# A change to a kernel

A Trainium2 kernel in raw Bass. Each change is traced through the code before it is run; then its result is given, and at the end why.

## The inputs

From the reference program:

~~~python
D_MODEL = 1024
BATCH = 1
SEQ = 512
DEPTH = 2
DEC_BATCH = 8
DEC_SEQ = 4
PAST_LEN = 2048
PAGE_SIZE = 128
HEAD_DIM = 64
N_Q_HEADS = 12
N_KV_HEADS = 4
GQA_GROUP = N_Q_HEADS // N_KV_HEADS
WINDOW = 128
Q_BLOCK = WINDOW
ROPE_THETA = 10000.0
CONV_CH = N_Q_HEADS * HEAD_DIM
CONV_W = 3
N_MEM = 256
N_X_HEADS = 4
X_DIM = N_X_HEADS * HEAD_DIM
D_FF = 4 * D_MODEL
N_MIXERS = 2
N_ATT_LAYERS = (DEPTH + 1) // 2
N_CONV_LAYERS = DEPTH // 2
ATT_IN = N_Q_HEADS * HEAD_DIM + 2 * N_KV_HEADS * HEAD_DIM + X_DIM
CONV_IN = 3 * CONV_CH + X_DIM
MIX_OUT = CONV_CH + X_DIM
EPS = 1e-6
NEG = -1e30
kernel_name = "hybrid_swa_sink_shortconv_memxattn_step"
_drawn_inputs = setup_inputs
def setup_inputs(seed: int = 0) -> dict:
    key = jax.random.key(seed)
    ks = jax.random.split(key, 24)
    f32 = jnp.float32
    def nrm(k, shape, scale=1.0):
        return jax.random.normal(k, shape, f32) * scale
    def gain(k, shape):
        return 1.0 + 0.05 * jax.random.normal(k, shape, f32)
    return {
        "x_prompt": nrm(ks[0], (BATCH, SEQ, D_MODEL)),
        "x_sample": nrm(ks[1], (DEC_BATCH, DEC_SEQ, D_MODEL)),
        "mem_prompt": nrm(ks[2], (BATCH, N_MEM, D_MODEL)),
        "cache_swa_k": nrm(ks[3], (N_ATT_LAYERS, DEC_BATCH, WINDOW, N_KV_HEADS, HEAD_DIM)),
        "cache_swa_v": nrm(ks[4], (N_ATT_LAYERS, DEC_BATCH, WINDOW, N_KV_HEADS, HEAD_DIM)),
        "state_conv": nrm(ks[5], (N_CONV_LAYERS, DEC_BATCH, CONV_W - 1, CONV_CH)),
        "cache_mem_k": nrm(ks[6], (DEPTH, DEC_BATCH, N_MEM, N_X_HEADS, HEAD_DIM)),
        "cache_mem_v": nrm(ks[7], (DEPTH, DEC_BATCH, N_MEM, N_X_HEADS, HEAD_DIM)),
        "norm_mix": gain(ks[8], (DEPTH, D_MODEL)),
        "w_in_att": nrm(ks[9], (N_ATT_LAYERS, D_MODEL, ATT_IN), D_MODEL ** -0.5),
        "q_norm_att": gain(ks[10], (N_ATT_LAYERS, HEAD_DIM)),
        "k_norm_att": gain(ks[11], (N_ATT_LAYERS, HEAD_DIM)),
        "sinks": nrm(ks[12], (N_ATT_LAYERS, N_Q_HEADS), 0.5),
        "w_in_conv": nrm(ks[13], (N_CONV_LAYERS, D_MODEL, CONV_IN), D_MODEL ** -0.5),
        "conv_w": nrm(ks[14], (N_CONV_LAYERS, CONV_W, CONV_CH), CONV_W ** -0.5),
        "norm_mem": gain(ks[15], (DEPTH, D_MODEL)),
        "w_mem_kv": nrm(ks[16], (DEPTH, D_MODEL, 2 * X_DIM), D_MODEL ** -0.5),
        "q_norm_x": gain(ks[17], (DEPTH, HEAD_DIM)),
        "k_norm_x": gain(ks[18], (DEPTH, HEAD_DIM)),
        "w_out": nrm(ks[19], (DEPTH, MIX_OUT, D_MODEL), MIX_OUT ** -0.5),
        "norm_mlp": gain(ks[20], (DEPTH, D_MODEL)),
        "w_up": nrm(ks[21], (DEPTH, D_MODEL, D_FF), D_MODEL ** -0.5),
        "w_down": nrm(ks[22], (DEPTH, D_FF, D_MODEL), D_FF ** -0.5),
    }
def setup_inputs(seed=0):
    import zlib
    import numpy as np
    out = dict(_drawn_inputs(seed))
    spreads = {}
    factors = {'q_norm_att': 5.609, 'sinks': 8.0, 'q_norm_x': 8.0}
    for name, (base, spread) in spreads.items():
        noise = np.random.default_rng([zlib.crc32(name.encode()), seed]).standard_normal(out[name].shape)
        drawn = base * np.exp(spread * noise) if base else spread * noise
        out[name] = __import__('jax').numpy.asarray(drawn.astype(out[name].dtype))
    for name, factor in factors.items():
        out[name] = (out[name] * factor).astype(out[name].dtype)
    return out
~~~

## The kernel

This version passes the check below. Parts that the changes do not touch are left out, as marked.

~~~python
from contextlib import ExitStack
import numpy as np
import concourse.bass as bass
from concourse import mybir
D = 1024
SEQ = 512
SB, ST = 8, 4
NS = SB * ST
NT = SEQ + NS
HALF = NT // 2
KC = D // 128
NMEM = 256
HD = 64
NQH, NKV, NXH = 12, 4, 4
GRP = NQH // NKV
CONVC = NQH * HD // 128
# ... lines 17 to 19 left out
QROW = 32
PAST = 2048
EPS = 1e-6
NEG = -1e30
SCALE = HD ** -0.5
DUO = 256
# ... lines 26 to 46 left out
def build_kernel(nc, xT, memT, wst, cst, rope, swakT, swav, xkT, xv, yT, o_kp, o_vp, o_cp, o_mk, o_mv,
# ... lines 48 to 51 left out
    def place(name, shape, dt=f32, at=None):
        size = int(np.prod(shape[1:])) * 4
        where = base[0] if at is None else at
        if at is None:
            base[0] += (size + 31) // 32 * 32
            assert base[0] <= nc.sbuf_usable_end, (name, base[0], nc.sbuf_usable_end)
        return nc.alloc_sbuf_tensor_at(name, shape, dt, offset=where), where
    X, _ = place("x_res", [128, KC, NT])
    act_hl, at_act = [], []
    for i in range(2):
        hi, where = place(f"act{i}_hi", [128, KC, NT], f32r)
        lo, _ = place(f"act{i}_lo", [128, KC, NT], f32r)
        act_hl.append((hi, lo))
# ... lines 65 to 70 stand in the diff
    at_s = at_v + 2 * (SEQ + 8) * 4
    sconv, _ = place("sconv", [128, CONVC, SB, ST + 2], at=at_s)
    oconv, _ = place("oconv", [128, CONVC, NT], at=at_s + CONVC * SB * (ST + 2) * 4)
    qpad1, _ = place("qpad1", [128, 2, SB, QROW], at=at_s + CONVC * (SB * (ST + 2) + NT) * 4)
    Zs = [z0, z1]
    NORM_TO = [0, 1, 1, 0]
    stage, _ = place("w_stage", [128, 2, KC, DUO])
    w_hi, at_whi = place("w_hi", [128, 2, KC, DUO], f32r)
    w_lo, at_wlo = place("w_lo", [128, 2, KC, DUO], f32r)
    wf_hl = [place(f"wf{i}", [128, 8, KC // 2, 128], f32r, at=w)[0] for i, w in enumerate((at_whi, at_wlo))]
    rstd, at_rstd = place("rstd", [128, NT])
    ptx, _ = place("ptx", [128, 2, 256], at=at_rstd)
    psq, at_psq = place("psq", [128, NT])
    pacc, _ = place("pacc", [128, NT])
    msq, at_msq = place("msq", [128, KC, NMEM])
    wsum, _ = place("w_sum", [128, 4, KC // 2, 128], at=at_msq)
    sm0, _ = place("sm0", [128, 6, 260], at=at_psq)
    sm2, _ = place("sm2", [128, 6, 260], at=at_psq + 6 * 260 * 4)
    sm = [sm0, sm1, sm2]
    tmp, at_tmp = place("tmp", [128, 6, NT])
    qs, _ = place("qs", [128, 2, SB, QROW], at=at_tmp)
# ... lines 92 to 97 stand in the diff
    nsink, _ = place("nsink", [128, 16])
    memk, _ = place("memk", [128, 2, 2, NMEM])
    memv, _ = place("memv", [128, 2, 2, NXH * HD])
    vp, at_vp = place("vp", [128, 4, NKV * HD])
    vn, _ = place("vn", [128, NKV * HD])
    xrows = [place(f"xrows{l}", [128, 2, NXH * HD], at=at_tmp + b * NT * 4)[0] for l, b in enumerate((4, 1))]
    ocross, _ = place("ocross", [128, 2, NT], at=at_vp)
    kt, at_kt = place("kt", [128, 2, SB, 132])
    memx, _ = place("memx", [128, KC, NMEM], at=at_kt)
    vb, at_vb = place("vb", [128, SB, NKV * HD])
    at_x2 = (at_vp + 31) // 32 * 32
    XF_SIZE = (KC // 2) * HALF * 4
    xf_hl = [[place(f"xf{l}_{i}", [128, 4, KC // 2, HALF], f32r, at=at_act[1 - l] + i * KC * NT * 4)[0] for i in range(2)]
             for l in range(2)]
    xf2_hl = [place(f"xf2_{i}", [128, 3, KC // 2, HALF], f32r, at=at_x2 + 3 * XF_SIZE * i)[0] for i in range(2)]
    kxs = [place(f"kx{i}", [128, 2, 4, NMEM], at=w)[0] for i, w in enumerate((at_kt, at_vb))]
    vxs = [place(f"vx{i}", [128, 2, 4, NXH * HD], at=w)[0] for i, w in enumerate((at_kt, at_vb))]
    pt, at_pt = place("pt", [128, 2, 2, 768])
    cs, _ = place("cs", [128, 2, NT], at=at_pt)
    st, _ = place("st", [128, 3, 3, 6])
    mst, _ = place("mst", [128, 4])
    kst, _ = place("kst", [128, 2, 3, NXH])
    tails, _ = place("tails", [128, CONVC, 2])
    stails, _ = place("stails", [128, CONVC, SB, 2])
    with ExitStack() as ctx:
        def sem(name):
            return ctx.enter_context(nc.semaphore(name))
        zps = [ctx.enter_context(nc.psum_tensor(f"zps{i}", [128, 2, 512], f32)) for i in range(2)]
        tps = ctx.enter_context(nc.psum_tensor("tps", [128, 2, 512], f32))
        ops = ctx.enter_context(nc.psum_tensor("ops", [128, 2, 512], f32))
        w_in = [sem(f"w_in{d}") for d in range(2)]
        w_his = [sem(f"w_his{d}") for d in range(2)]
        w_his_part, w_los_part, w_his_half, w_los_half = (sem(s) for s in ("w_his_part", "w_los_part", "w_his_half", "w_los_half"))
        zeroed, one_rdy = sem("zeroed"), sem("one_rdy")
        w_los = [sem(f"w_los{d}") for d in range(2)]
        z_full = [sem(f"z_full{s}") for s in range(2)]
        z_free = [sem(f"z_free{s}") for s in range(2)]
        ld = {n: sem("ld_" + n) for n in ("con", "con2", "mem0", "mem1", "mem2", "mem3", "w0", "w1", "w2", "w3", "x", "x1", "rope", "kt", "vb", "kx0", "kx1", "vx0", "vx1")}
        m_hi, m_sq, m_los = sem("m_hi"), sem("m_sq"), [sem(f"m_lo{l}") for l in range(2)]
        k_sq, k_ms, k_sd, k_r, k_n, k_t, mk_out = (sem(s) for s in ("k_sq", "k_ms", "k_sd", "k_r", "k_n", "k_t", "mk_out"))
        x0_sq, x0_add = sem("x0_sq"), sem("x0_add")
        a_his, a_los = sem("a_his"), sem("a_los")
# ... lines 140 to 145 stand in the diff
        u_sq, u_hi, u_lo = sem("u_sq"), sem("u_hi"), sem("u_lo")
        w_sum12, w_sum34, w_sum1, w_sum2 = sem("w_sum12"), sem("w_sum34"), sem("w_sum1"), sem("w_sum2")
        w_hi_a11, w_hi_s12, w_hi_s34 = (sem("w_hi_" + s) for s in ("a11", "s12", "s34"))
        w_lo_a11, w_lo_s12, w_lo_s34 = (sem("w_lo_" + s) for s in ("a11", "s12", "s34"))
        x_raw, x_his, x_los = sem("x_raw"), sem("x_his"), sem("x_los")
        x_sq, x_add = sem("x_sq"), sem("x_add")
        prod = {i: sem(f"prod_{i}") for i in (1, 2, 5, 6, 7)}
        t1_out, u2_out, u5_out = sem("t1_out"), sem("u2_out"), sem("u5_out")
        c11_out, c12_out, c22_out, h2_out, u_relu = (sem(s) for s in ("c11_out", "c12_out", "c22_out", "h2_out", "u_relu"))
        y_mul, u_sq2 = sem("y_mul"), sem("u_sq2")
        g_s, g_max, g_exp, g_r, g_p, g_pv, g_t, g_pt, g_o, g_ohi, g_olo = (
            sem("g_" + s) for s in ("s", "max", "exp", "r", "p", "pv", "t", "pt", "o", "ohi", "olo"))
        qp_rdy, kt_new = sem("qp_rdy"), sem("kt_new")
        c_o, c_tail, c_read, c_hi, c_lo = (sem("c_" + s) for s in ("o", "tail", "read", "hi", "lo"))
# ... lines 160 to 165 stand in the diff
        eps = eps_t[:, 0:1]
        def gain(norm, k):
            return con[:, C_G + 8 * norm + k:C_G + 8 * norm + k + 1]
        def hgain(i, a=0, b=128):
            return con[a:b, C_HG + i:C_HG + i + 1]
        def tap(j, c):
            return con[:, C_CW + 6 * j + c:C_CW + 6 * j + c + 1]
        def halves(ap2d):
            return ap2d.rearrange("p (h t) -> p h t", h=2)
        def zp(slot, n=HALF):
# ... lines 176 to 196 left out
        def bank_b(n):
            return zps[n % 2][:, 0, 0:HALF]
        def bank_c(n):
            return zps[n % 2][:, 1, 0:HALF]
        def bank_a(n):
            return ops[:, n % 2, 0:HALF]
        def half_tmp(buf, i):
            return tmp[:, buf, i * HALF:(i + 1) * HALF]
# ... lines 205 to 212 left out
        NORMS = [("att", 0, i) for i in range(8)]
        N_QX = [len(NORMS), len(NORMS) + 2]
# ... lines 215 to 225 left out
        def key_raw(tb):
            return tmp[:, 4, tb * 256:(tb + 1) * 256]
        def key_sq(tb):
            return tmp[:, tb, 0:256]
        def key_normed(tb):
            return tmp[:, 5, tb * 256:(tb + 1) * 256]
# ... lines 232 to 245 left out
        def first_sink(j):
            kind, a, b = GR[j]
            return {"swa": 6 * b, "ss": NQH}.get(kind)
# ... lines 249 to 333 left out
        def _(sp):
            for i in range(4):
                c = slice(2 * i, 2 * i + 2)
                sp.dma_start(memx[:, c, :], memT[:, c, :]).then_inc(ld[f"mem{i}"], 16)
                sp.dma_start(stage[:, 0, c], wst[0, :, c]).then_inc(ld[f"w{i}"] if i < 3 else w_in[0], 16)
            for h in range(2):
                c = slice(4 * h, 4 * h + 4)
                sp.dma_start(stage[:, 1, c], wst[1, :, c]).then_inc(w_in[1] if h else ld["w3"], 16)
            def swapped(r):
# ... lines 343 to 345 left out
                for to in range(0, 128, 32):
                    sp.dma_start(tmp[to:to + 32, 4 + r % 2, :], z0[to ^ 32:(to ^ 32) + 32, r, :]).then_inc(r_sw[r % 2], 16)
# ... lines 348 to 364 left out
            sp.wait_ge(ld["vb"], 16)
# ... lines 366 to 387 left out
        def _(pe):
            tfree, ofree = [None], [None]
            def take(cell):
                if cell[0] is not None:
                    pe.wait_ge(*cell[0])
            def panel(q, p, hi, lo, c0=0, c1=NT, ready=None, order=range(KC), between=None):
# ... lines 394 to 399 left out
                for j, k in enumerate(order):
                    if ready is not None:
                        pe.wait_ge(*ready(j))
                    for i, (w_, r_) in enumerate(((w_hi, hi), (w_hi, lo), (w_lo, hi))):
                        for h in range(parts):
                            mm = pe.matmul(zps[slot][:, h, 0:n], w_[:, d, k, w:w + 128],
                                           r_[:, k, c0 + h * n:c0 + (h + 1) * n],
                                           start=(j == 0 and i == 0), stop=(j == KC - 1 and i == 2))
                    if j == KC - 1:
                        mm.then_inc(z_full[slot], 1)
                    if between is not None:
                        between(j, mm)
            def colsum(n, cols):
# ... lines 413 to 415 left out
                    pe.wait_ge(x0_add, KC - 1)
                else:
                    pe.wait_ge(sq_acc, 1)
                take(tfree)
                parts = 2 if cols > 512 else 1
                w = cols // parts
                for h in range(parts):
                    mm = pe.matmul(tps[:, h, 0:w], ones, pacc[:, h * w:(h + 1) * w], start=True, stop=True)
# ... lines 424 to 429 stand in the diff
                    mm = pe.matmul(tps[:, h, 0:HALF], headones, tmp[:, n % 2, h * HALF:(h + 1) * HALF], start=True, stop=True)
                mm.then_inc(n_ms, 1)
                tfree[0] = (n_dev, n + 1)
            def memory_products(l, p, k):
                d, tb = p // 2, p % 2
                c = l * NMEM + tb * 128
                for i, (w_, r_) in enumerate(((w_hi, 0), (w_hi, 1), (w_lo, 0))):
                    mm = pe.matmul(zps[tb][:, d, 0:256], act_hl[1][r_][:, k, c:c + 128], w_[:, d, k, :],
                                   start=(k == 0 and i == 0), stop=(k == KC - 1 and i == 2))
                if k == KC - 1:
                    mm.then_inc(z_full[tb], 1)
# ... lines 441 to 465 left out
            def memory_sums():
                pe.wait_ge(one_rdy, 1)
                pe.wait_ge(m_sq, KC)
                for tb in range(2):
                    for k in range(KC):
                        mm = pe.matmul(tps[:, tb, 0:1], msq[:, k, tb * 128:(tb + 1) * 128], one[:, :],
                                       start=(k == 0), stop=(k == KC - 1))
                mm.then_inc(s_full, 1)
                tfree[0] = (s_sd, 1)
            def turn_keys(m):
# ... lines 476 to 479 left out
                for c in range(2):
                    mm = pe.transpose(ops[:, tb, c * 128:(c + 1) * 128], key_normed(tb)[:, c * 128:(c + 1) * 128], ident)
                mm.then_inc(k_t, 1)
                ofree[0] = (mk_out, m + 1)
            def turn_v(c):
                taken(pe, Q_ATT + 2, 2 + c)
                take(ofree)
                for t in range(4):
                    pe.transpose(ops[:, 0, t * 128:(t + 1) * 128], z0[:, 10 + c, t * 128:(t + 1) * 128], ident)
                pe.transpose(ops[0:NS, 1, 0:128], z0[:, 10 + c, SEQ:NT], ident).then_inc(v_t, 1)
                ofree[0] = (v_out, 1 + c)
            def score_pair(j, p):
                kind, a, b = GR[j]
                n = PAIR0[j] + p - PAIR0[1]
                if j == 0 and p == 0:
                    take(ofree)
                    ofree[0] = (g_max, PAIR0[1])
# ... lines 497 to 500 left out
                if j >= G_L1 and p == 0:
                    take(tfree)
                if kind == "swa":
# ... lines 504 to 506 left out
                    for hf in range(2):
                        r = slice(64 * hf, 64 * hf + 64)
                        mm = pe.matmul(score_cols(j, p, hf), z0[r, 2 + b * 3 + p, a * 128:(a + 1) * 128],
                                       z0[r, b, max(a - 1, 0) * 128:(a + 1) * 128], start=True, stop=True)
                if kind == "xp":
                    pe.wait_ge(n_out, N_QX[a] + 2)
                    pe.wait_ge(mk_out, 4)
                    for hf in range(2):
                        r, t = slice(64 * hf, 64 * hf + 64), b % 2 * 2 + p
                        mm = pe.matmul(score_cols(j, p, hf), Zs[a][r, (8 if a == 0 else 0) + b // 2, t * 128:(t + 1) * 128],
                                       memk[r, a, b // 2, :], start=True, stop=True)
                if kind == "ss":
                    pe.wait_ge(kt_new, 2)
                    pe.wait_ge(qp_rdy, 1)
                    for hf in range(2):
                        for i in range(4):
                            mm = pe.matmul(score_cols(j, p, hf)[32 * i:32 * i + 32, :], qs[:, p, 4 * hf + i, :],
                                           kt[:, p, 4 * hf + i, :], start=True, stop=True)
                if kind == "sx":
                    pe.wait_ge(qp_rdy, 2 + a)
                    for hb in range(2):
                        pe.wait_ge(ld[f"kx{hb}"], 16 * (a + 1))
                        for hp in range(2):
                            for i in range(4):
                                mm = pe.matmul(score_cols(j, p, hb)[32 * i:32 * i + 32, :], (qpad0, qpad1)[a][:, hp, 4 * hb + i, :],
                                               kxs[hb][:, hp, i, :], start=(hp == 0), stop=(hp == 1))
                mm.then_inc(g_s, 1)
                if j >= G_L1:
                    tfree[0] = (g_max, PAIR0[j] + p + 1)
            def turn_pair(j, p):
# ... lines 537 to 548 left out
                bank = tps[:, n % 2]
                for i in range(2):
                    u = 2 * p + i
                    for t in range(width(j) // 128):
                        mm = pe.transpose(bank[:, t * 256 + i * 128:t * 256 + (i + 1) * 128], sm[slot(j)][:, u, t * 128:(t + 1) * 128], ident)
                    if GR[j][0] == "ss":
                        mm = pe.transpose(bank[0:NS, 256 + i * 128:256 + (i + 1) * 128], sm[slot(j)][:, u, 160:192], ident)
                mm.then_inc(g_t, 1)
                tfree[0] = (g_pt, n + 1)
            def values(j):
# ... lines 559 to 575 left out
                for i, t in enumerate(tiles):
                    for hf in range(2):
                        h = 2 * hp + hf
                        v = vp[:, t, h * 64:(h + 1) * 64] if kind == "swa" else memv[:, a, t, h * 64:(h + 1) * 64]
                        mm = pe.matmul(ops[64 * hf:64 * hf + 64, hp, half * 256:half * 256 + n], v,
# ... lines 581 to 587 left out
            def values_ss():
# ... lines 589 to 591 left out
                for hp in range(2):
                    for hb in range(2):
# ... lines 594 to 596 left out
                        for i in range(4):
                            at = c + QROW * i
                            mm = pe.matmul(ops[32 * i:32 * i + 32, 0, c:c + 128], pts[:, 0, at:at + QROW],
                                           vb[:, 4 * hb + i, hp * 128:(hp + 1) * 128], start=False, stop=True, skip_group_check=True)
                mm.then_inc(g_o, 1)
            def turn_sample_rows():
# ... lines 603 to 606 left out
                for hp in range(2):
                    for hb in range(2):
                        c = hp * 256 + hb * 128
                        mm = pe.transpose(ops[:, 1, c:c + 128], xrows[0][:, hp, hb * 128:(hb + 1) * 128], ident)
                mm.then_inc(g_o, 1)
            def values_sx(l):
# ... lines 613 to 617 left out
                for hb in range(2):
                    pe.wait_ge(ld[f"vx{hb}"], 16 * (l + 1))
                    for i in range(4):
                        s_ = 4 * hb + i
                        for t in range(2):
                            mm = pe.matmul(ops[32 * i:32 * i + 32, 1 - l, hb * 256:(hb + 1) * 256],
                                           probs[:, t, s_ * QROW:(s_ + 1) * QROW], vxs[hb][:, t, i, :], start=(t == 0), stop=(t == 1))
                mm.then_inc(g_o, 1)
            def turn_rows(l):
# ... lines 627 to 630 left out
                for hb in range(2):
                    for c in range(2):
                        mm = pe.transpose(ops[:, l, c * 256 + hb * 128:c * 256 + (hb + 1) * 128], xrows[l][:, hb, c * 128:(c + 1) * 128], ident)
                mm.then_inc(g_o, 1)
# ... lines 635 to 651 left out
            def panel_by_halves(q, p, hi, lo):
                d, slot, w = p // 2, p % 2, (p % 2) * 128
                pe.wait_ge(z_free[slot], q * 2 + p // 2)
                for h in range(2):
                    for k in range(KC):
                        for i, (w_, r_) in enumerate(((w_hi, hi), (w_hi, lo), (w_lo, hi))):
                            mm = pe.matmul(zps[slot][:, h, 0:HALF], w_[:, d, k, w:w + 128], r_[:, k, h * HALF:(h + 1) * HALF],
                                           start=(k == 0 and i == 0), stop=(k == KC - 1 and i == 2))
                    mm.then_inc((z_half, z_full[slot])[h], 1)
            def product(i, bank, l, begin, fresh, done, n=0):
                fw, fx = PRODUCTS[i]
                fw = fw[n % 2] if i == 1 else fw
                for a in range(KC // 2):
                    if fresh:
                        pe.wait_ge(x_los, 24 * l + 6 * a + X_STEP[i])
                    for j, (pw, px) in enumerate(((0, 0), (0, 1), (1, 0))):
                        mm = pe.matmul(bank, wf_hl[pw][:, fw, a, :], x_form(l, px, fx, a)[:, 0, :], start=(begin and a == 0 and j == 0),
                                       stop=(a == KC // 2 - 1 and j == 2), skip_group_check=True)
                mm.then_inc(done, 1)
# ... lines 671 to 739 left out
                memory_panel(l, p)
            pe.wait_ge(ld["con2"], 16)
            turn_keys(0)
            turn_keys(1)
            memory_panel(1, 3)
            for i in range(12):
                panel(Q_ATT + i // 4, i % 4, *act_hl[0], ready=normed(0) if i == 0 else None,
# ... lines 747 to 754 stand in the diff
                if i == 11:
                    turn_v(0)
            attention_0()
            out_proj(Q_OUT0, 0, lambda k: (g_olo, O0_READY[k]), range(KC))
            mlp(Q_MLP0, 0, 3)
            def chunk_read(k, mm):
                if k < EARLY:
                    mm.then_inc(c_read, 1)
            for i in range(20):
# ... lines 764 to 769 left out
                if i in (1, 2):
                    headsum(N_QX[1] + i - 1)
# ... lines 772 to 784 left out
        def _(dve):
# ... lines 786 to 790 left out
            def split_lo(q, d):
                dve.wait_ge(w_his[d], q + 1)
                dve.tensor_tensor(w_lo[:, d], stage[:, d], w_hi[:, d].bitcast(f32), ALU.subtract).then_inc(w_los[d], 1)
# ... lines 794 to 796 left out
            def lo_s12(u):
                dve.wait_ge(w_hi_s12, u + 1)
                dve.tensor_tensor(w_form(1, W_S1, 2), wsum[:, 0:2], w_form(0, W_S1, 2).bitcast(f32), ALU.subtract).then_inc(w_lo_s12, 1)
# ... lines 800 to 816 left out
            def lo_s34(u):
                dve.wait_ge(w_hi_s34, u + 1)
                dve.tensor_tensor(w_form(1, W_S3, 2), wsum[:, 2:4], w_form(0, W_S3, 2).bitcast(f32), ALU.subtract).then_inc(w_lo_s34, 1)
            def lo_a11(u, n):
                dve.wait_ge(w_hi_a11, u + 1)
                dve.tensor_tensor(w_form(1, W_A11[n % 2])[:, 0], w_block(n % 2, 0, 0), w_form(0, W_A11[n % 2])[:, 0].bitcast(f32),
                                  ALU.subtract).then_inc(w_lo_a11, 1)
            def lo_a12_a22(q, n):
# ... lines 825 to 827 left out
                dve.tensor_tensor(w_form(1, W_A12, 2), src, w_form(0, W_A12, 2).bitcast(f32), ALU.subtract).then_inc(w_los[d], 1)
            def take_scaled(q, p, out, cols=NT):
                full(dve, q, p)
                if cols > 512:
                    ins = dve.tensor_tensor(halves(out), zp(p % 2), halves(rstd[:, :]), ALU.mult)
                else:
                    ins = dve.tensor_tensor(out, zps[p % 2][:, 0, 0:cols], rstd[:, 0:cols], ALU.mult)
                ins.then_inc(z_free[p % 2], 1)
            def inv_rms(n, cols):
                dve.wait_ge(s_sd, n)
                dve.reciprocal(rstd[:, 0:cols], tmp[:, 2, 0:cols]).then_inc(s_rstd, 1)
                dve.wait_ge(s_rstd, n)
            def head_norm(n):
                kind, l, i = NORMS[n]
# ... lines 842 to 848 stand in the diff
                if n != N_QX[0] + 1:
                    head_norm_out(n)
            def head_norm_out(n):
# ... lines 852 to 857 stand in the diff
                dve.tensor_tensor(z, z, cs[:, 0, :], ALU.mult)
                link(dve.tensor_tensor(other, other, cs[:, 1, :], ALU.mult))
                dve.tensor_tensor(z, z, other, ALU.add).then_inc(r_last, 1)
            def key_sums(m):
                dve.wait_ge(k_sq, m + 1)
                dve.tensor_reduce(kst[:, m % 2, 0, :], by_head(key_sq(m % 2)), mybir.AxisListType.X, ALU.add).then_inc(k_ms, 1)
            def key_norm(m):
                dve.wait_ge(k_sd, m + 1)
# ... lines 866 to 869 left out
                dve.tensor_tensor(by_head(key_normed(m % 2)), by_head(key_raw(m % 2)),
                                  kst[:, m % 2, 2, :].unsqueeze(2).broadcast_to([128, NXH, HD]), ALU.mult).then_inc(k_n, 1)
# ... lines 872 to 876 left out
            def norm_lo(n, k, norm):
                dve.wait_ge(a_his, 4 * n + k + 1)
                hi, lo = act_hl[NORM_TO[n]]
                dve.scalar_tensor_tensor(out=lo[:, k, :], in0=X[:, k, :], scalar=gain(norm, k),
                                         in1=hi[:, k, :].bitcast(f32), op0=ALU.mult, op1=ALU.subtract).then_inc(a_los, 1)
            def residual(q, m):
# ... lines 883 to 885 left out
                dve.tensor_tensor(halves(X[:, m, :]), zp(p % 2), halves(X[:, m, :]), ALU.add).then_inc(z_free[p % 2], 1)
            def scaled_residual(q, m):
                p = m % 4
                full(dve, q + m // 4, p)
                dve.tensor_tensor(halves(tmp[:, 0, :]), zp(p % 2), halves(rstd[:, :]), ALU.mult).then_inc(y_mul, 1)
                return p
            def max_pair(j, p):
# ... lines 893 to 903 left out
                for hf in range(2):
# ... lines 905 to 912 left out
                    ins = dve.tensor_tensor_reduce(out=sm[b][:, u, 0:w], in0=score_cols(j, p, hf), in1=mask, scale=-SCALE, scalar=first,
# ... lines 914 to 919 left out
            def scale(j):
                at, w = slot(j), width(j)
                if any(scaled_by(j, u) == "dve" for u in range(2 * pairs(j))):
                    dve.wait_ge(g_r, j + 1)
                for u in range(2 * pairs(j)):
                    if scaled_by(j, u) == "dve":
                        dve.tensor_scalar(sm[at][:, u, 0:w], sm[at][:, u, 0:w], st[:, at, 2, u:u + 1], None, ALU.mult).then_inc(g_pv, 1)
            def product_lo(n):
# ... lines 928 to 931 left out
                for dst, src in product_parts(n):
                    ins = dve.tensor_tensor(dst(lo, 0), src, dst(hi, 0).bitcast(f32), ALU.subtract)
                ins.then_inc(g_olo, 1)
            def attention_0():
                for j in range(1, G_L1 + 4):
                    if j == 2:
                        head_norm_out(N_QX[0] + 1)
# ... lines 939 to 952 left out
            def raw_even(l, norm, a):
# ... lines 954 to 957 left out
                dve.scalar_tensor_tensor(out=x_tmp(a, T_D5), in0=x[:, 0:HALF], scalar=gain(norm, 2 * a), in1=x_tmp(a, T_Y),
                                         op0=ALU.mult, op1=ALU.subtract).then_inc(x_raw, 1)
            def raw_odd(l, norm, a):
                x0, x1, g0, g1 = X[:, 2 * a, :], X[:, 2 * a + 1, :], gain(norm, 2 * a), gain(norm, 2 * a + 1)
                dve.scalar_tensor_tensor(out=x_tmp(a, T_D7), in0=x1[:, HALF:NT], scalar=g1, in1=x_tmp(a, T_Y),
                                         op0=ALU.mult, op1=ALU.subtract).then_inc(x_raw, 1)
# ... lines 964 to 967 left out
                dve.scalar_tensor_tensor(out=x_tmp(a, T_T4), in0=x1[:, 0:HALF], scalar=g1, in1=x_tmp(a, T_D6),
                                         op0=ALU.mult, op1=ALU.subtract).then_inc(x_raw, 1)
            def form_lo(l, norm, a, step):
# ... lines 971 to 978 left out
                dve.scalar_tensor_tensor(out=x_form(l, 1, f, a, n), in0=src, scalar=by, in1=x_form(l, 0, f, a, n).bitcast(f32),
                                         op0=ALU.mult, op1=ALU.subtract).then_inc(x_los, 1)
# ... lines 981 to 1032 left out
            def mean_square(n):
                dve.wait_ge(s_full, n)
                dve.tensor_scalar(halves(tmp[:, 0, :]), tps[:, :, 0:HALF], 1.0 / D, EPS, ALU.mult, ALU.add).then_inc(s_sd, 1)
                dve.wait_ge(s_sd, n)
                dve.reciprocal(rstd[:, :], tmp[:, 0, :]).then_inc(s_rstd, 1)
                dve.wait_ge(s_rstd, n)
            def last_residual(q, m, y0):
                p = m % 4
                for h in range(2):
# ... lines 1042 to 1046 left out
                    dve.tensor_tensor(tmp[:, 0, c], zps[p % 2][:, h, 0:HALF], rstd[:, c], ALU.mult).then_inc(y_mul, 1)
                    dve.wait_ge(y_mul, y0 + (m + 1 + h))
                    dve.tensor_tensor(X[:, m, c], tmp[:, 0, c], X[:, m, c], ALU.add).then_inc(y_half, 1)
            def mlp_group(q, l, u0, y0, stat=None, then=None, more=True, last=False):
# ... lines 1051 to 1083 left out
                for m in range(8):
# ... lines 1085 to 1098 left out
                    dve.tensor_tensor(X[:, m, :], tmp[:, 0, :], X[:, m, :], ALU.add).then_inc(z_free[p % 2], 1)
# ... lines 1100 to 1108 left out
            def memory_lo(l, k):
                cols = slice(l * NMEM, (l + 1) * NMEM)
                dve.wait_ge(m_hi, KC * l + k + 1)
                dve.scalar_tensor_tensor(out=act_hl[1][1][:, k, cols], in0=memx[:, k, :], scalar=gain(4 + l, k),
                                         in1=act_hl[1][0][:, k, cols].bitcast(f32), op0=ALU.mult,
                                         op1=ALU.subtract).then_inc(m_los[l], 1)
            dve.wait_ge(ld["con"], 16)
            for i in range(4):
                c = slice(2 * i, 2 * i + 2)
                dve.wait_ge(ld[f"mem{i}"], 16)
# ... lines 1119 to 1124 left out
                dve.tensor_tensor(w_lo[:, 0, c], stage[:, 0, c], w_hi[:, 0, c].bitcast(f32), ALU.subtract).then_inc(
                    w_los_part if i < 3 else w_los[0], 1)
            def split_lo_halves(q, d):
                for half, made, n, done in ((0, w_his_half, q + 1, w_los_half), (1, w_his[d], q + 1, w_los[d])):
                    c = slice(half * 4, half * 4 + 4)
                    dve.wait_ge(made, n)
                    dve.tensor_tensor(w_lo[:, d, c], stage[:, d, c], w_hi[:, d, c].bitcast(f32), ALU.subtract).then_inc(done, 1)
            split_lo_halves(0, 1)
            link(dve.tensor_scalar(hgain_n[:, :], con[:, C_HG:C_HG + 4], -0.5 / HD, None, ALU.mult))
# ... lines 1134 to 1159 left out
            dve.wait_ge(ld["con2"], 16)
            for i in range(12):
                q, p = Q_ATT + i // 4, i % 4
                if i == 0:
                    inv_rms(2, NT)
                if i == 11:
                    rotate_last()
                take_scaled(q, p, z0[:, i, :])
                if 0 < i < 10:
                    split_next(q, p)
# ... lines 1170 to 1177 stand in the diff
            mlp(Q_MLP0, 0, 3, (2, 1))
            def mixer_lo(n):
                c = O1_ORDER[n]
                dve.wait_ge(c_hi, n + 1)
                src = oconv[:, c, :] if c < 6 else ocross[:, c - 6, :]
                dve.tensor_tensor(act_hl[1][1][:, c, :], src, act_hl[1][0][:, c, :].bitcast(f32), ALU.subtract).then_inc(c_lo, 1)
            for i in range(20):
                q, p = Q_CONV + i // 4, i % 4
# ... lines 1186 to 1193 left out
                else:
# ... lines 1195 to 1197 left out
                    take_scaled(q, p, tmp[:, 4 if what != 1 else 5, :])
                    taken(dve, q, p)
                    if what == 1:
# ... lines 1201 to 1207 left out
                        dve.tensor_tensor(v[:, 2:SEQ + 2], tmp[:, 4, 0:SEQ], tmp[:, 5, 0:SEQ], ALU.mult)
                        link(dve.tensor_tensor(sconv[:, c, :, 2:ST + 2], by_b(tmp[:, 4, SEQ:NT]), by_b(tmp[:, 5, SEQ:NT]), ALU.mult))
                        y, ys = tmp[:, 0, 0:SEQ], by_b(tmp[:, 0, SEQ:NT])
# ... lines 1211 to 1218 left out
                    if what == 2:
                        dve.tensor_tensor(oconv[:, c, :], tmp[:, 4, :], tmp[:, 0, :], ALU.mult).then_inc(c_o, 1)
                if i in (1, 2):
                    head_norm(N_QX[1] + i - 1)
# ... lines 1223 to 1235 left out
        def _(act):
            sd_free = [None]
            def copy(out, in_, **kw):
                return act.activation(out, in_, ACT.Copy, **kw)
            def split_hi(q, d, first=False):
# ... lines 1241 to 1243 left out
                copy(w_hi[:, d], stage[:, d]).then_inc(w_his[d], 1)
# ... lines 1245 to 1247 left out
            def root(src, dst, mean_of, sem_in, n, sem_out, free):
                act.wait_ge(sem_in, n)
                if sd_free[0]:
                    act.wait_ge(*sd_free[0])
                act.activation(dst, src, ACT.Sqrt, bias=eps, scale=1.0 / mean_of).then_inc(sem_out, 1)
                sd_free[0] = free
            def root_tokens(n, cols):
                src, dst = tps[:, :, 0:HALF], halves(tmp[:, 2, :])
                root(src, dst, D, s_full, n, s_sd, (s_rstd, n))
# ... lines 1257 to 1263 stand in the diff
            def square(n):
                taken(act, *norm_panel(n))
# ... lines 1266 to 1271 stand in the diff
                b, w = slot(j), width(j) + (first_sink(j) is not None)
                act.wait_ge(g_max, PAIR0[j] + p + 1)
                for hf in range(2):
                    u = unit(j, p, hf)
                    ins = act.activation(sm[b][:, u, 0:w], sm[b][:, u, 0:w], ACT.Exp, bias=st[:, b, 0, u:u + 1],
                                         scale=-1.0, accum_out=st[:, b, 1, u:u + 1])
                if p == pairs(j) - 1:
                    ins.then_inc(g_exp, 1)
            def probs_out(j, p):
                kind, n = GR[j][0], PAIR0[j] + p
                act.wait_ge(g_t, n + 1)
                c = slice(256 * p, 256 * p + 256)
                bank = tps[:, n % 2].rearrange("p (t c) -> p t c", t=2)
                if kind == "ss":
                    copy(pts[:, 0, c], bank[:, 0])
                    ins = copy(pts[0:NS, 1, c], bank[0:NS, 1])
                elif j == J_SX[0]:
                    ins = copy(ptx[:, :, :], bank)
                elif width(j) == 128:
                    ins = copy(pt[:, j % 2, 0, c], bank[:, 0])
                else:
                    ins = copy(pt[:, j % 2, :, c], bank)
                ins.then_inc(g_pt, 1)
            def product_out(n):
# ... lines 1296 to 1298 left out
                if n == P_SS:
                    copy(xrows[0][:, :, :], ops[:, 0, :].rearrange("p (b n) -> p b n", b=2)).then_inc(g_ohi, 1)
                    return
                if n in P_ROWS:
                    l = P_ROWS.index(n)
                    copy(xrows[l][:, :, :], ops[:, 1 - l, :].rearrange("p (b n) -> p b n", b=2)).then_inc(g_ohi, 1)
                    return
                for dst, src in product_parts(n):
                    ins = copy(dst(act_hl[0][0], 0) if n < P_L0 else dst(ocross, 6), src)
                ins.then_inc(g_ohi, 1)
            def turned_v(c):
                act.wait_ge(v_t, 1 + c)
                copy(vp[:, :, c * 128:(c + 1) * 128], ops[:, 0, :].rearrange("p (t d) -> p t d", t=4))
                copy(vn[0:NS, c * 128:(c + 1) * 128], ops[0:NS, 1, 0:128]).then_inc(v_out, 1)
# ... lines 1313 to 1324 left out
            def form_hi(l, norm, a, step):
# ... lines 1326 to 1330 left out
                f, n, src, by = {1: (X_B11, 1, X[:, 2 * a, 0:HALF].unsqueeze(1), gain(norm, 2 * a)),
# ... lines 1332 to 1336 left out
                copy(x_form(l, 0, f, a, n), src, scale=by).then_inc(x_his, 1)
# ... lines 1338 to 1358 left out
            def hi_s12(q, u, n):
# ... lines 1360 to 1365 left out
                copy(w_form(0, W_S1, 2), wsum[:, 0:2]).then_inc(w_hi_s12, 1)
            def hi_s34(q, u, n):
# ... lines 1368 to 1372 left out
                copy(w_form(0, W_S3, 2), wsum[:, 2:4]).then_inc(w_hi_s34, 1)
            def hi_a11(q, u, n):
# ... lines 1375 to 1379 left out
                copy(w_form(0, W_A11[n % 2])[:, 0], w_block(n % 2, 0, 0)).then_inc(w_hi_a11, 1)
            def hi_a12_a22(q, u, n):
# ... lines 1382 to 1386 left out
                copy(w_form(0, W_A12, 2), src).then_inc(w_his[d], 1)
            def copy_t1(u, n, early):
# ... lines 1389 to 1391 left out
                copy(t1_buf(n), bank_b(n)).then_inc(t1_out, 1)
            def copy_u5(u, n, early):
# ... lines 1394 to 1396 left out
                copy(u5_buf, bank_c(n)).then_inc(u5_out, 1)
            def copy_u2(q, u, n):
# ... lines 1399 to 1403 left out
                copy(u2_buf(n), bank_b(n)).then_inc(u2_out, 1)
            def squared_1(q, u, h, n, early):
# ... lines 1406 to 1408 left out
                act.activation(tmp[:, 3, :], tmp[:, 0, :], ACT.Relu).then_inc(u_relu, 1)
# ... lines 1410 to 1426 left out
            def mlp_group(q, l, u0, early=False, stat=False, then=None, last=False, more=True):
                for n in range(4):
# ... lines 1429 to 1455 left out
                    else:
# ... lines 1457 to 1459 left out
                        copy(w_hi[:, 0], stage[:, 0]).then_inc(w_his[0], 1)
# ... lines 1461 to 1496 left out
            def memory_hi(l, k):
                copy(act_hl[1][0][:, k, l * NMEM:(l + 1) * NMEM], memx[:, k, :], scale=gain(4 + l, k)).then_inc(m_hi, 1)
            act.dma_start(con[:, 0:C_IDENT], cst[:, 0:C_IDENT]).then_inc(ld["con"], 16)
            def take_memory(l, p):
# ... lines 1501 to 1503 left out
                if p >= 2:
                    copy(memv[:, l, tb, :], zps[tb][:, p // 2, 0:256], scale=mst[:, 2 + tb:3 + tb]).then_inc(z_free[tb], 1)
# ... lines 1506 to 1508 left out
                copy(key_raw(tb), zps[tb][:, p // 2, 0:256], scale=mst[:, 2 + tb:3 + tb]).then_inc(z_free[tb], 1)
# ... lines 1510 to 1513 left out
            def root_keys(m):
                act.wait_ge(k_ms, m + 1)
                act.activation(kst[:, m % 2, 1, :], kst[:, m % 2, 0, :], ACT.Sqrt, bias=eps, scale=1.0 / HD).then_inc(k_sd, 1)
            def keys_out(m):
                l, tb = m // 2, m % 2
                act.wait_ge(k_t, m + 1)
                copy(memk[:, l, :, tb * 128:(tb + 1) * 128], ops[:, tb, 0:256].rearrange("p (c n) -> p c n", c=2),
                     scale=hgain(4 + l)).then_inc(mk_out, 1)
# ... lines 1522 to 1527 left out
            act.wait_ge(ld["con"], 16)
            for i in range(4):
                c = slice(2 * i, 2 * i + 2)
                act.wait_ge(ld[f"mem{i}"], 16)
                for k in (2 * i, 2 * i + 1):
                    memory_hi(0, k)
                if i < 3:
                    act.wait_ge(ld[f"w{i}"], 16)
                else:
                    act.wait_ge(w_in[0], 16)
                copy(w_hi[:, 0, c], stage[:, 0, c]).then_inc(w_his_part if i < 3 else w_his[0], 1)
                for k in (2 * i, 2 * i + 1):
                    act.activation(msq[:, k, :], memx[:, k, :], ACT.Square).then_inc(m_sq, 1)
            act.wait_ge(ld["w3"], 16)
            copy(w_hi[:, 1, 0:4], stage[:, 1, 0:4]).then_inc(w_his_half, 1)
            act.wait_ge(w_in[1], 16)
            copy(w_hi[:, 1, 4:8], stage[:, 1, 4:8]).then_inc(w_his[1], 1)
            act.dma_start(X[:, 0:4, :], xT[:, 0:4, :]).then_inc(ld["x"], 16)
            for k in range(KC):
                memory_hi(1, k)
            root(tps[:, :, 0:1], mst[:, 0:2].unsqueeze(2), D, s_full, 1, s_sd, (s_rstd, 1))
            act.wait_ge(w_in[0], 32)
            act.wait_ge(z_full[1], 1)
            copy(w_hi[:, 0, 0:4], stage[:, 0, 0:4]).then_inc(w_his_half, 1)
            act.dma_start(con[:, C_IDENT:C_N], cst[:, C_IDENT:C_N]).then_inc(ld["con2"], 16)
            act.dma_start(X[:, 4:8, :], xT[:, 4:8, :]).then_inc(ld["x1"], 16)
            take_memory(0, 0)
            take_memory(0, 1)
            copy(w_hi[:, 0, 4:8], stage[:, 0, 4:8]).then_inc(w_his[0], 1)
            square_key(0, 0)
            square_key(0, 1)
            act.wait_ge(ld["x"], 16)
# ... lines 1560 to 1575 left out
            act.wait_ge(ld["x1"], 16)
            for k in range(4, KC):
                norm_hi(0, k, 0)
            take_memory(1, 3)
            for k in range(3, KC):
                square_x0(k)
            split_hi(2, 1)
            keys_out(0)
            keys_out(1)
            root_keys(2)
            root_keys(3)
            for i in range(12):
                if i:
                    split_next(Q_ATT + i // 4, i % 4)
                if i in (2, 3):
                    keys_out(i)
                if i == 0:
                    act.dma_start(cs[:, :, :], rope).then_inc(ld["rope"], 16)
# ... lines 1594 to 1601 stand in the diff
                if i == 11:
                    turned_v(0)
            attention_0()
            act.wait_ge(kp_out, 16)
            act.wait_ge(vn_out, 32)
            act.wait_ge(win_out, 32)
            out_proj(Q_OUT0, 0, 2)
            mlp(Q_MLP0, 0, (2, 1), False)
            def mixer_hi(n):
# ... lines 1611 to 1615 left out
                copy(act_hl[1][0][:, c, :], oconv[:, c, :] if c < 6 else ocross[:, c - 6, :]).then_inc(c_hi, 1)
            for i in range(20):
# ... lines 1618 to 1623 left out
                if i < 2:
                    square(N_QX[1] + i)
                if i in (1, 2):
                    root_heads(N_QX[1] + i - 1)
# ... lines 1628 to 1647 left out
        def _(pool):
# ... lines 1649 to 1668 left out
            def spread_queries(src, dst):
                for h in range(4):
                    r = slice(64 * (h % 2), 64 * (h % 2) + 64)
# ... lines 1672 to 1674 left out
            def scale(j):
                kind, a, b = GR[j]
                at, w = slot(j), width(j)
                pool.wait_ge(g_r, j + 1)
                for u in range(2 * pairs(j)):
                    if scaled_by(j, u) == "dve":
                        continue
                    ins = pool.tensor_scalar(sm[at][:, u, 0:w], sm[at][:, u, 0:w], st[:, at, 2, u:u + 1], None, ALU.mult)
# ... lines 1683 to 1692 left out
            pool.memset(eps_t[:, :], EPS).then_inc(zeroed, 1)
# ... lines 1694 to 1699 left out
            pool.dma_start(kt[:, :, :, 0:128], swakT).then_inc(ld["kt"], 16)
            pool.dma_start(vb[:, :, :], swav).then_inc(ld["vb"], 16)
            pool.wait_ge(ld["rope"], 16)
# ... lines 1703 to 1708 left out
            pool.wait_ge(n_ms, N_QX[0] + 2)
            pool.memset(qs[:, :, :, :], 0.0)
            link(pool.memset(qpad0[:, :, :, :], 0.0))
            pool.wait_ge(ld["kt"], 16)
# ... lines 1713 to 1716 left out
            for c in range(6):
                if c == 5:
                    pool.wait_ge(r_last, 1)
                for hf in range(2):
                    r, at = slice(64 * hf, 64 * hf + 64), (hf * GRP + c % GRP) * ST
# ... lines 1722 to 1725 left out
            for j in range(G_L1):
                scale(j)
                if j == J_SS:
                    pool.wait_ge(g_p, scaled(j, pairs(j) - 1)[0])
                    pool.wait_ge(n_out, N_QX[0] + 2)
                    spread_queries(lambda hp: z0[:, 8 + hp, :], qpad0)
                    pool.wait_ge(qp_rdy, 2)
                if j == J_SS + 2:
                    pool.wait_ge(win_out, 32)
                    pool.wait_ge(g_s, PAIR0[J_SS + 1])
                    pool.dma_start(kxs[0][:, :, :, :], xkT[0, 0]).then_inc(ld["kx0"], 16)
                    pool.wait_ge(g_o, P_SS + 1)
                    pool.dma_start(kxs[1][:, :, :, :], xkT[0, 1]).then_inc(ld["kx1"], 16)
# ... lines 1739 to 1858 left out
~~~

## The check

Each version is built for the chip and then run in the instruction-level simulator with its race detector on. The run must end, and the outputs must be finite and agree with the reference within bounds. A version can fail by a data race, a semaphore race, a deadlock, NaN or inf, wrong values, a read of memory that it has not written, or a refusal by the build. The simulator fills memory that was never written with NaN and refuses most reads of bytes that still belong to an earlier tile.

## Change 1, to the kernel above

~~~diff
--- before.py
+++ after.py
@@ -65,6 +65,8 @@
         at_act.append(where)
     z0, _ = place("z0", [128, 12, NT], at=at_act[1])
     sm1, _ = place("sm1", [128, 6, 260], at=at_act[1] + 12 * NT * 4)
+    sq_hi, _ = place("sq_hi", [128, 2, NT], f32r, at=at_act[1] + 12 * NT * 4)
+    sq_lo, _ = place("sq_lo", [128, 2, NT], f32r, at=at_act[1] + 14 * NT * 4)
     z1, _ = place("z1", [128, 2, NT], at=at_act[0])
     at_v = at_act[0] + 2 * NT * 4
     vconv, _ = place("vconv", [128, 2, SEQ + 8], at=at_v)
@@ -92,6 +94,7 @@
     qpad0, _ = place("qpad0", [128, 2, SB, QROW], at=at_tmp + 2 * SB * QROW * 4)
     pts, _ = place("pts", [128, 2, 4 * 128], at=at_tmp + 4 * SB * QROW * 4)
     con, _ = place("con", [128, C_N])
+    head_r, _ = place("head_r", [128, 128], f32r)
     hgain_n, _ = place("hgain_n", [128, 4])
     one, _ = place("one", [128, 1])
     eps_t, _ = place("eps_t", [128, 1])
@@ -140,6 +143,7 @@
         sq_acc, pool_ch = sem("sq_acc"), sem("pool_chain")
         s_full, s_sd, s_rstd = sem("s_full"), sem("s_sd"), sem("s_rstd")
         n_sq, n_ms, n_inv, n_inv2, n_dev, n_out = (sem("n_" + s) for s in ("sq", "ms", "inv", "inv2", "dev", "out"))
+        h_rdy, n_hi, n_lo = sem("h_rdy"), sem("n_hi"), sem("n_lo")
         r_sw, r_out, r_last = [sem(f"r_sw{i}") for i in range(2)], sem("r_out"), sem("r_last")
         v_t, v_out = sem("v_t"), sem("v_out")
         ch = sem("dve_chain")
@@ -160,6 +164,10 @@
         b_out, kp_out, win_out, vn_out, stored = (sem(s) for s in ("b_out", "kp_out", "win_out", "vn_out", "stored"))
         z_half, y_half = sem("z_half"), sem("y_half")
         y_out, st_rdy = sem("y_out"), sem("st_rdy")
+        def sums_at(i):
+            return {8: (6, 7), 9: (8,), 10: (9,)}.get(i, (i - 2,) if 2 <= i < 8 else ())
+        def sums_bank(n):
+            return ops if n % 2 and n < N_QX[0] else tps
         ident = con[:, C_IDENT:C_IDENT + 128]
         ones = con[:, C_ONES:C_ONES + 128]
         headones = con[:, C_HEAD:C_HEAD + 128]
@@ -424,6 +432,18 @@
                 mm.then_inc(s_full, 1)
                 tfree[0] = (s_sd, n)
             def headsum(n):
+                if n < N_QX[1]:
+                    pe.wait_ge(h_rdy, 1)
+                    pe.wait_ge(n_lo, n + 1)
+                    free, bank = (ofree, ops) if n % 2 and n < N_QX[0] else (tfree, tps)
+                    take(free)
+                    for h in range(2):
+                        c = slice(h * HALF, (h + 1) * HALF)
+                        pe.matmul(bank[:, h, 0:HALF], head_r[:, :], sq_hi[:, n % 2, c], start=True, stop=False)
+                        mm = pe.matmul(bank[:, h, 0:HALF], head_r[:, :], sq_lo[:, n % 2, c], start=False, stop=True)
+                    mm.then_inc(n_ms, 1)
+                    free[0] = (n_dev, n + 1)
+                    return
                 pe.wait_ge(n_sq, n + 1)
                 take(tfree)
                 for h in range(2):
@@ -747,8 +767,8 @@
                       between=(lambda k, mm: colsum(2, NT) if k == 1 else None) if i == 1 else None)
                 if i in (2, 3):
                     turn_keys(i)
-                if 1 <= i <= 10:
-                    headsum(i - 1)
+                for n in sums_at(i):
+                    headsum(n)
                 if i == 10:
                     for p in range(pairs(0)):
                         score_pair(0, p)
@@ -842,7 +862,7 @@
                 dve.wait_ge(n_inv2, n + 1)
                 taken(dve, *norm_panel(n))
                 y0, y0_sq = tmp[:, 2, :], tmp[:, 3, :]
-                dve.scalar_tensor_tensor(out=halves(y0_sq), in0=tps[:, :, 0:HALF], scalar=HD * EPS, in1=halves(y0_sq),
+                dve.scalar_tensor_tensor(out=halves(y0_sq), in0=sums_bank(n)[:, :, 0:HALF], scalar=HD * EPS, in1=halves(y0_sq),
                                          op0=ALU.add, op1=ALU.mult).then_inc(n_dev, 1)
                 dve.wait_ge(n_dev, n + 1)
                 link(dve.scalar_tensor_tensor(out=y0_sq, in0=y0_sq, scalar=-3.0 * HD, in1=y0, op0=ALU.add, op1=ALU.mult))
@@ -852,6 +872,9 @@
                 src = norm_src(n)
                 dve.scalar_tensor_tensor(out=src, in0=src, scalar=hgain_n[:, norm_gain(n):norm_gain(n) + 1], in1=tmp[:, 3, :],
                                          op0=ALU.mult, op1=ALU.mult).then_inc(n_out, 1)
+            def square_lo(n):
+                dve.wait_ge(n_hi, n + 1)
+                dve.tensor_tensor(sq_lo[:, n % 2, :], tmp[:, n % 2, :], sq_hi[:, n % 2, :].bitcast(f32), ALU.subtract).then_inc(n_lo, 1)
             def rotate_last():
                 z, other = z0[:, 7, :], tmp[:, 5, :]
                 dve.wait_ge(r_sw[1], 64 * 4)
@@ -1170,8 +1193,10 @@
                 if i == 10:
                     for p in range(pairs(0)):
                         max_pair(0, p)
-                if 1 <= i <= 10:
-                    head_norm(i - 1)
+                if i < 10:
+                    square_lo(i)
+                for n in sums_at(i):
+                    head_norm(n)
             attention_0()
             dve.wait_ge(kp_out, 16)
             out_proj(Q_OUT0, 0, 2)
@@ -1257,7 +1282,7 @@
             def root_heads(n):
                 act.wait_ge(n_ms, n + 1)
                 act.wait_ge(*sd_free[0])
-                act.activation(halves(tmp[:, 2, :]), tps[:, :, 0:HALF], ACT.Abs_reciprocal_sqrt, bias=eps, scale=1.0 / HD).then_inc(n_inv, 1)
+                act.activation(halves(tmp[:, 2, :]), sums_bank(n)[:, :, 0:HALF], ACT.Abs_reciprocal_sqrt, bias=eps, scale=1.0 / HD).then_inc(n_inv, 1)
                 act.wait_ge(n_inv, n + 1)
                 act.activation(tmp[:, 3, :], tmp[:, 2, :], ACT.Square).then_inc(n_inv2, 1)
                 sd_free[0] = (n_out, n + 1)
@@ -1266,6 +1291,9 @@
                 if n >= 2:
                     act.wait_ge(n_ms, n - 1)
                 act.activation(tmp[:, n % 2, :], norm_src(n), ACT.Square).then_inc(n_sq, 1)
+                if n < N_QX[1]:
+                    act.wait_ge(n_sq, n + 1)
+                    copy(sq_hi[:, n % 2, :], tmp[:, n % 2, :]).then_inc(n_hi, 1)
             def norm_hi(n, k, norm):
                 copy(act_hl[NORM_TO[n]][0][:, k, :], X[:, k, :], scale=gain(norm, k)).then_inc(a_his, 1)
             def exp_pair(j, p):
@@ -1594,8 +1622,8 @@
                     root_tokens(2, NT)
                 if i < 10:
                     square(i)
-                if 1 <= i <= 10:
-                    root_heads(i - 1)
+                for n in sums_at(i):
+                    root_heads(n)
                 if i == 10:
                     for p in range(pairs(0)):
                         exp_pair(0, p)
~~~

### Trace

1. The hunks, in order.
   - `place` adds `sq_hi` at `at_act[1] + 12*NT*4` and `sq_lo` at `+ 14*NT*4`, both f32r [128, 2, NT], over the start of `sm1`.
   - `head_r` [128, 128] f32r is placed after `con`, 512 bytes per partition.
   - Semaphores `h_rdy`, `n_hi`, `n_lo` are created.
   - `sums_at` and `sums_bank` give the step and the PSUM tensor (`ops` or `tps`) of each head sum.
   - `headsum` gets a branch for `n < N_QX[1]`: it waits on `h_rdy` and `n_lo`, then runs two matmuls per half with `head_r`.
   - The PE loop calls `headsum` for `sums_at(i)`.
   - `head_norm` reads `sums_bank(n)`.
   - `square_lo` is added on DVE and increments `n_lo`.
   - The DVE loop calls `square_lo(i)` for i < 10 and `head_norm` over `sums_at(i)`.
   - `root_heads` reads `sums_bank(n)`.
   - `square` gets a copy into `sq_hi`, incrementing `n_hi`.
   - The ACT loop calls `root_heads` over `sums_at(i)`.

2. Indices. `NORMS` starts with 8 entries and `N_QX = [len(NORMS), len(NORMS) + 2]`, so N_QX = [8, 10]. The new branch covers n = 0 to 9. `sums_at`: i=0 and i=1 give none, i=2 gives 0, i=3 gives 1, on to i=7 giving 5; i=8 gives (6, 7), i=9 gives 8, i=10 gives 9, i=11 none. Each n from 0 to 9 appears once, in ascending order.

3. Placement. NT = 544. `act1_hi` and `act1_lo` are each 8*NT*4 bytes and adjacent, so `at_act[1] + 12*NT*4` lies at chunk 4 of `act1_lo`. `sq_hi` takes chunks 4 and 5, `sq_lo` 6 and 7, ending exactly at 16*NT*4. `z0` ends at 12*NT*4, so it is not touched. Do the memory products still read these chunks? They read `act_hl[1][r_]` before the attention panels in PE order. `square(0)` first waits `taken(act, *norm_panel(0))`, a wait on an attention panel, and the PE page states that matmuls start and complete in program order. The memory reads are therefore over before `sq_hi` is written.

4. ACT and DVE, first trip. `square(0)` writes `tmp[:, 0, :]`, increments `n_sq` to 1, waits `n_sq >= 1`, and `copy(sq_hi[:, 0, :], ...)` raises `n_hi` to 1. DVE `square_lo(0)` waits `n_hi >= 1`, subtracts into `sq_lo[:, 0, :]` and raises `n_lo` to 1. Both operands are SBUF and at most two tensor inputs are used. Both f32r tensors are written under their own names.

5. Reuse at n=2. ACT waits `n_ms >= 1` before `tmp[:, 0, :]` and `sq_hi[:, 0, :]` are rewritten. `n_ms` reaching 1 means `headsum(0)` has finished, and that sum itself waited `n_lo >= 1`. So both the PE reads and the DVE read of the first use would be ordered, provided `headsum(0)` runs.

6. PE, first head sum. At i=2 the loop runs `turn_keys(2)` and then `headsum(0)`. With n=0 < 10 the first line is `pe.wait_ge(h_rdy, 1)`. Who increments `h_rdy`? The name appears in three places: its creation in `h_rdy, n_hi, n_lo = sem("h_rdy"), ...`, nothing on ACT, DVE, Pool or SP in any hunk, and this wait. Correction of the count: that is two places, the creation and the wait.

7. Could a left-out line increment it? The left-out lines are untouched by the change, and `h_rdy` does not exist in the passing kernel: its semaphore line is an added one. The hunk offsets also account for every added line up to 1594: +2, +3, +4, +8, +20, +23, +25, +28 agree with the headers. No extra hunk lies between them, and none follows the ACT loop hunk. `n_hi` and `n_lo`, created on the same line, do have their increments in `square` and `square_lo`; `h_rdy` has none. The semaphore stays at 0.

8. The same question for `head_r`: who writes it? It is placed at a fresh address with no alias printed, and its only use is as `head_r[:, :]` in the two matmuls. No hunk copies `headones` into it. Read, it would be memory never written. The matmuls that read it stand behind the `h_rdy` wait on the same PE stream, so that read is never reached in simulated execution.

9. Consequence of the wait. PE stops at i=2 before any `n_ms` increment. ACT completes `square(2)` only if `n_ms >= 1`, which never comes, so ACT stops there. DVE at i=2 finishes `take_scaled` for the panel and then waits in `square_lo(2)` for `n_hi >= 3`, while only 2 increments exist. PE waits for a semaphore with no producer, and ACT and DVE wait behind PE. The outputs are never completed.

10. The remaining places, had PE continued.
    - `turn_keys(3)` leaves `ofree = (mk_out, 4)`; `headsum(1)` at i=3 takes that before writing `ops`. ACT performs `keys_out(3)` ahead of `root_heads(1)` in the same trip, so no cycle.
    - At i=8, ACT `square(8)` needs `n_ms >= 7`, which `headsum(6)` gives. It needs `n_lo >= 7` and `n_dev >= 5`, both from earlier trips. `headsum(7)` needs `n_dev >= 6` on `ops`, from `head_norm(5)` at i=7.
    - At i=10, `score_pair(0, 0)` takes `ofree = (n_dev, 8)`, so DVE's read of sum 7 in `ops` is ordered before the score writes.
    - `sums_bank` matches the choice in `headsum` for every n: odd n below 8 use `ops`, the others `tps`.
    - The accumulation pair uses `start=True` then `start=False` in the same bank with nothing between, so the written bits are sound.

11. Space grows by 512 bytes, since `sq_hi` and `sq_lo` alias existing bytes. The total before the change cannot be formed, as not all sizes are printed.

12. Weighing. The unmet `h_rdy` wait is certain on every schedule and comes before the unwritten read of `head_r`. No printed line forms an earlier race or an illegal operand. The forecast is a deadlock at the third attention panel, with PE stuck in `headsum(0)`. An uninitialised-read report would need the wait to pass, which no line allows.

Verdict before the run: it deadlocks (chance of passing: 2 in 100).

### Result

The version deadlocked.

~~~text
DeadlockException: Deadlock detected!
simulate(): machine quiescent with 20 timeline(s) still parked — deadlock:
  core 0 I-11381: parked on SemWait { wait: SyncWait { sync_type: semaphore, id: 164, ant_name: Some("r_sw0"), wait_mode: sem_ge_imm, wait_value: Some(64), wait_reg: None }, receive_overhead_ns: 35 }
  core 0 I-150: parked on SemWait { wait: SyncWait { sync_type: semaphore, id: 145, ant_name: Some("mk_out"), wait_mode: sem_ge_imm, wait_value: Some(4), wait_reg: None }, receive_overhead_ns: 0 }
  core 0 I-656: parked on SemWait { wait: SyncWait { sync_type: semaphore, id: 161, ant_name: Some("h_rdy"), wait_mode: sem_ge_imm, wait_value: Some(1), wait_reg: None }, receive_overhead_ns: 12 }
[cut]
~~~

## Trying a fix

Steps 6 to 8 found it: the message's `h_rdy` wait for 1 is the first line of `headsum`, and nothing increments that semaphore or writes `head_r`. One DVE copy of `headones`, placed after the `con2` wait, supplies both; `n_hi` and `n_lo` already have producers.

~~~diff
--- before.py
+++ after.py
@@ -1182,4 +1182,5 @@
                 key_norm(m)
             dve.wait_ge(ld["con2"], 16)
+            dve.tensor_copy(head_r[:, :], headones).then_inc(h_rdy, 1)
             for i in range(12):
                 q, p = Q_ATT + i // 4, i % 4
~~~

The copy runs after DVE's `con` and `con2` waits, so its source has landed, and it waits on nothing later, so no cycle forms. PE then reads a written f32r tensor. No semaphore or space is added. The remaining risk is a fault the deadlock hid, in the `sm1` bytes that `sq_hi` and `sq_lo` share or in the `ops` rotation; the printed waits order both, which makes passing likely. Chance of passing: 87 in 100.

The patched version passed the check.

The patched version passed, which confirms that one copy supplies both the increment and the data; it was not run on a chip. The patch cures the fault and keeps the whole change, at the price of one more DVE instruction ahead of the attention panels. The forecast's "the printed waits order both" rests partly on left-out lines: the bodies of `taken` and `slot`, and the start of `max_pair`. The pass reports no race there.

## Why change 1 failed

The rule comes from the code and the message: a wait needs an increment that brings the semaphore to its value. Before the change `headsum` used `headones`, a part of `con`, and PE had waited on `ld["con2"]` before `turn_keys(0)`. The new operand `head_r` has no load behind it, so it needs a writer of its own, and an increment alone would have released the matmuls onto unwritten bytes.

A chip would hang too (not run): the Trainium skill's page on debugging hangs names an unsatisfiable set of semaphore waits as a cause.

The trace in hindsight. The forecast was right, and by the real cause. Step 6 decided it by asking who increments the semaphore; its "three places" is put right to two in the same step. Step 7 backed it with the hunk offsets, which recount correctly up to +28. Step 8's second fault, the unwritten tile, is real and lay behind the same wait; the patched version does not have it, because the added copy writes it. Step 3 leaned on `taken`, whose body is left out, for the reuse of the `act1_lo` bytes; the passing run reports no race there. One detail is false and bears on nothing: step 1 puts both new tiles over the start of `sm1`, but only `sq_hi` begins there. `sq_lo` begins 2*NT*4 = 4352 bytes in, covers the rest of the 6240 bytes of `sm1` and runs past its end.

To carry over. When a change adds a wait or a tile, find for each new wait the increments that bring its semaphore to the awaited value, and for each new tile a writer ordered before its first read; here the one missing copy was both.
